# A change to a kernel

A Trainium2 kernel in Tile. Each change is traced through the code before it is run; then its result is given, and at the end why.

## The inputs

From the reference program:

~~~python
D_MODEL = 1024
BATCH = 1
SEQ = 512
DEPTH = 1
CHUNK = 64
N_ATTN_HEADS = 8
HEAD_DIM = 64
D_ATTN = N_ATTN_HEADS * HEAD_DIM
D_LRU = D_MODEL - D_ATTN
N_LRU_BLOCKS = 8
LRU_BLOCK = D_LRU // N_LRU_BLOCKS
CONV_WIDTH = 4
LRU_C = 8.0
N_IDX_HEADS = 8
IDX_DIM = 64
TOPK_MAX = 256
Q_BLOCK = 128
NUM_BUCKETS = 32
MAX_DISTANCE = 128
D_FF = 2816
N_MOD = 9
EPS = 1e-6
SPLIT_SIZES = (D_ATTN, D_ATTN, D_ATTN, N_IDX_HEADS * IDX_DIM, IDX_DIM, N_IDX_HEADS, D_LRU, D_LRU)
D_IN = sum(SPLIT_SIZES)
kernel_name = "hymba_dsa_rglru_macaron_block"
_drawn_inputs = setup_inputs
def setup_inputs(seed: int = 0) -> dict:
    key = jax.random.key(seed)
    ks = jax.random.split(key, 40)
    f32 = jnp.float32
    def nrm(k, shape, scale):
        return jax.random.normal(k, shape, f32) * scale
    def gain(k, shape):
        return 1.0 + 0.1 * jax.random.normal(k, shape, f32)
    L, D = DEPTH, D_MODEL
    a0 = jax.random.uniform(ks[20], (L, D_LRU), f32, 0.9, 0.999)
    a_base = a0 ** (1.0 / LRU_C)
    lru_lambda = jnp.log(a_base) - jnp.log1p(-a_base)
    return {
        "x": nrm(ks[0], (BATCH, SEQ, D), 1.0),
        "c": nrm(ks[1], (BATCH, D), 1.0),
        "w_ada": nrm(ks[2], (L, D, N_MOD * D), 0.5 * D ** -0.5),
        "b_ada": nrm(ks[3], (L, N_MOD * D), 0.02),
        "ffn1_pre_g": gain(ks[4], (L, D)),
        "ffn1_post_g": gain(ks[5], (L, D)),
        "ffn1_w_gate": nrm(ks[6], (L, D, D_FF), D ** -0.5),
        "ffn1_w_up": nrm(ks[7], (L, D, D_FF), D ** -0.5),
        "ffn1_w_down": nrm(ks[8], (L, D_FF, D), D_FF ** -0.5),
        "mix_pre_g": gain(ks[9], (L, D)),
        "mix_post_g": gain(ks[10], (L, D)),
        "w_in": nrm(ks[11], (L, D, D_IN), D ** -0.5),
        "rel_bias": nrm(ks[12], (NUM_BUCKETS, N_ATTN_HEADS), 0.5),
        "lru_conv_w": nrm(ks[13], (L, CONV_WIDTH, D_LRU), CONV_WIDTH ** -0.5),
        "lru_conv_b": nrm(ks[14], (L, D_LRU), 0.02),
        "lru_w_a": nrm(ks[15], (L, N_LRU_BLOCKS, LRU_BLOCK, LRU_BLOCK), LRU_BLOCK ** -0.5),
        "lru_b_a": nrm(ks[16], (L, D_LRU), 0.02),
        "lru_w_i": nrm(ks[17], (L, N_LRU_BLOCKS, LRU_BLOCK, LRU_BLOCK), LRU_BLOCK ** -0.5),
        "lru_b_i": nrm(ks[18], (L, D_LRU), 0.02),
        "lru_lambda": lru_lambda,
        "attn_out_g": gain(ks[21], (L, D_ATTN)),
        "lru_out_g": gain(ks[22], (L, D_LRU)),
        "w_out": nrm(ks[23], (L, D, D), D ** -0.5),
        "ffn2_pre_g": gain(ks[24], (L, D)),
        "ffn2_post_g": gain(ks[25], (L, D)),
        "ffn2_w_gate": nrm(ks[26], (L, D, D_FF), D ** -0.5),
        "ffn2_w_up": nrm(ks[27], (L, D, D_FF), D ** -0.5),
        "ffn2_w_down": nrm(ks[28], (L, D_FF, D), D_FF ** -0.5),
    }
def setup_inputs(seed=0):
    import zlib
    import numpy as np
    out = dict(_drawn_inputs(seed))
    spreads = {}
    factors = {'ffn1_post_g': 2.82,
     'lru_conv_b': 4.772,
     'lru_b_a': 64.0,
     'lru_b_i': 64.0,
     'attn_out_g': 2.692,
     'ffn2_pre_g': 2.874,
     'ffn2_post_g': 3.955,
     'lru_w_a': 3.559,
     'lru_out_g': 4.956}
    for name, (base, spread) in spreads.items():
        noise = np.random.default_rng([zlib.crc32(name.encode()), seed]).standard_normal(out[name].shape)
        drawn = base * np.exp(spread * noise) if base else spread * noise
        out[name] = __import__('jax').numpy.asarray(drawn.astype(out[name].dtype))
    for name, factor in factors.items():
        out[name] = (out[name] * factor).astype(out[name].dtype)
    return out
~~~

## The kernel

This version passes the check below. Parts that the changes do not touch are left out, as marked.

~~~python
import concourse.bass as bass
from concourse import mybir
# ... lines 3 to 8 stand in the diff
PSUM = bass.MemoryType.PSUM
P = 128
S = 512
D = 1024
ND = D // P
FF = 2816
THIRDS = ((0, 7), (7, 14), (14, 22))
NH = 8
TOPK = 128
EPS = 1e-6
NEG = -3.0e38
MASKED = -1.0e30
RAW = 3
RING = 6
AHEAD = 4
NSTART = 3
NHALF = 10
COLS = {}
_at = 0
for _name, _n in (("c", 8), ("b_ada", 72), ("g1pre", 8), ("g1post", 8), ("gmpre", 8), ("gmpost", 8),
                  ("g2pre", 8), ("g2post", 8), ("gattn", 4), ("glru", 4), ("convw", 16), ("convb", 4),
                  ("b_a", 4), ("b_i", 4), ("lam", 4)):
# ... lines 31 to 37 stand in the diff
    def __init__(self, src, shape, lo):
        self.src, self.shape, self.lo_eng = src, shape, lo
        self.uses = 0
        self.raw = self.hi = self.lo = None
class Item:
    def __init__(self, us, fn, load=None):
        self.us, self.fn, self.load = us, fn, load
        if load is not None:
            load.uses += 1
class Blocks:
    def __init__(self, tiles):
        self.tiles = tiles
    def __getitem__(self, k):
        return self.tiles[k // 4][:, k % 4]
    def pair(self, e, tok=FULL):
        return self.tiles[e // 2][:, 2 * (e % 2):2 * (e % 2) + 2, tok]
def two(ap):
    return ap.unsqueeze(1).to_broadcast([P, 2, ap.shape[1]])
class Build:
    def __init__(self, tc, pools, ins, out):
        self.tc, self.nc = tc, tc.nc
        (self.const, self.blkp, self.ring, self.work, self.small, self.psum, self.dram) = pools
        self.i = ins
        self.out = out
        self.items = []
# ... lines 63 to 74 stand in the diff
        return self.work.tile([P, 2, 256], F32, name=name, tag="w2")
    def bank(self, tag):
        return self.psum.tile([P, S], F32, name=tag, tag=tag, bufs={"mm": 4, "wo": 2, "aux": 2}[tag])
# ... lines 78 to 80 left out
    def aux(self):
        return self.bank("aux")
    def col(self, name, k=0, n=1):
        a = COLS[name] + k
        return self.cols[:, a:a + n]
    def add_bg(self, gen, rate=1.0, first=False):
        self.bg.append([gen, 0.0, rate, first])
        return gen
    def step(self, e):
        if e[3]:
            with self.tc.high_priority():
                return next(e[0])
        return next(e[0])
# ... lines 94 to 102 left out
    def drain(self, gen):
        for e in list(self.bg):
            if e[0] is gen:
                try:
                    while True:
# ... lines 108 to 113 stand in the diff
    def feed_dma(self):
        while self.nd < len(self.order) and self.waiting < RAW:
            l = self.order[self.nd]
            l.raw = self.ring.tile([P] + list(l.shape), F32, name="raw", tag="raw", bufs=RAW)
# ... lines 118 to 120 left out
    def split(self, l):
        nc = self.nc
        l.hi = self.ring.tile([P] + list(l.shape), F32R, name="hi", tag="hi", bufs=RING)
        l.lo = self.ring.tile([P] + list(l.shape), F32R, name="lo", tag="lo", bufs=RING)
        nc.scalar.activation(l.hi, l.raw, AF.Copy)
        eng = nc.gpsimd if l.lo_eng == "pool" else nc.vector
        eng.tensor_tensor(l.lo, l.raw, l.hi.bitcast(F32), op=ALU.subtract)
# ... lines 128 to 135 left out
    def run(self):
# ... lines 137 to 142 left out
        done = 0
        for it in self.items:
            if it.load is None:
                it.fn()
            else:
                done = max(done, pos[id(it.load)])
# ... lines 149 to 153 left out
            self.tick(it.us)
    def add(self, us, fn, load=None):
        self.items.append(Item(us, fn, load))
# ... lines 157 to 162 stand in the diff
                    loads[k] = make(k)
                def fn(l, k=k, half=half):
# ... lines 165 to 171 stand in the diff
        for q, kt in enumerate(kts):
# ... lines 173 to 198 stand in the diff
            nc.tensor.transpose(pb[:, c * P:(c + 1) * P], s3[:, c:c + 1].to_broadcast([P, P]), self.ident)
        r = self.w2("rf") if n == 4 else self.small.tile([P, 256], F32, name="r", tag="r", bufs=2)
        nc.scalar.activation(r[:, :n * P], pb[:, :n * P], AF.Copy)
        res.append(r)
        yield 0.6
# ... lines 204 to 209 left out
        nc.gpsimd.tensor_scalar(h32, u, gamma, 0.0 if beta is None else beta, op0=ALU.mult, op1=ALU.add)
    def make_h(self, x, r, hi, lo, gamma, beta, eng=None):
# ... lines 212 to 215 left out
        nc.vector.tensor_tensor(lo, h32, hi.bitcast(F32), op=ALU.subtract)
# ... lines 217 to 222 left out
        nc.vector.tensor_tensor(lo, h32, hi.bitcast(F32), op=ALU.subtract)
    def square_pair(self, st, src, eng):
        nc = self.nc
        first = "sum" not in st
        sq = self.sum_tile() if first else self.w2p("sq")
# ... lines 228 to 231 left out
            eng.tensor_tensor(st["sum"], st["sum"], sq, op=ALU.add)
    def sum_tile(self):
        return self.small.tile([P, 2, 256], F32, name="ssum", tag="ssum", bufs=3)
    def square_one(self, st, k, src, eng):
        nc = self.nc
        if k == 0:
            st["sum"] = self.sum_tile()
        part = st["sum"][:, k % 2]
        if k < 2:
            nc.scalar.activation(part, src, AF.Square)
        else:
# ... lines 243 to 258 stand in the diff
                for j in range(2):
                    nc.gpsimd.tensor_scalar(z[:, j], t[:, j], a[:, 2 * e + j:2 * e + j + 1], 0.0, op0=ALU.mult, op1=ALU.add)
                nc.gpsimd.tensor_tensor(x, x, z, op=ALU.add)
# ... lines 262 to 267 left out
            if hs is None:
                nc.sync.dma_start(self.out[:, 2 * e:2 * e + 2, tok], x)
            else:
                self.square_pair(st2, x, nc.vector)
# ... lines 272 to 281 stand in the diff
            yield 1.3
    def mod_chain(self, w, acc, k0, n):
        nc = self.nc
        for k in range(n):
# ... lines 286 to 288 left out
            else:
                nc.vector.scalar_tensor_tensor(acc, w[:, k], ck, acc, op0=ALU.mult, op1=ALU.add)
    def mod_task(self):
        nc = self.nc
        ng = 14
# ... lines 294 to 300 stand in the diff
        yield 3.0
        acc = {}
        for g in range(ng + 1):
# ... lines 304 to 317 left out
        pt = self.aux()
# ... lines 319 to 333 left out
    def m(self, j):
        return self.modc[:, 8 * j:8 * j + 8]
    def start(self):
# ... lines 337 to 340 left out
        w0 = [None] * ND
        groups = ((0,), (1,), (2, 3), (4, 5), (6, 7))
# ... lines 343 to 354 stand in the diff
            w0[k] = Load(self.i["w0"][k], (6, P), "pool")
            w0[k].raw = self.ring.tile([P, 6, P], F32, name="raw", tag="raw", bufs=RAW)
            nc.sync.dma_start(w0[k].raw, w0[k].src)
# ... lines 358 to 364 stand in the diff
        fetch_w(0)
        fetch(1)
# ... lines 367 to 369 left out
        self.eps = c.tile([P, 1], F32, name="eps")
        nc.vector.memset(self.eps, EPS)
        self.modc = c.tile([P, 72], F32, name="modc")
        self.cs = c.tile([P, 8], F32, name="cs")
# ... lines 374 to 380 stand in the diff
            k, n = g[0], 256 * len(g)
            accs[k] = self.small.tile([P, 512], F32, name="macc", tag="macc", bufs=2)
            step = 8 // len(wa[k])
            for e, w in enumerate(wa[k]):
                self.mod_chain(w, accs[k][:, :n], e * step, step)
        for d in range(ND):
            sq = self.w2("sq")
            nc.scalar.activation(sq, self.X[d], AF.Square)
            if d == 0:
                total = sq
            else:
                nc.vector.tensor_tensor(total, total, sq, op=ALU.add)
        res = []
        for _ in self.rstd_steps(total.unsqueeze(1), 1, 4, D, res):
# ... lines 395 to 437 left out
    def first_product(self, ps, l, j, k):
        hi, lo = self.h
# ... lines 440 to 443 left out
    def act_tile(self, f, pg, pu, tok):
# ... lines 445 to 448 left out
        nc.vector.tensor_tensor(a[:, :n], pu[:, :n], sg[:, :n], op=ALU.mult)
        hi, lo = self.act[0][f][:, tok], self.act[1][f][:, tok]
        nc.scalar.activation(hi, a[:, :n], AF.Copy)
        nc.vector.tensor_tensor(lo, a[:, :n], hi.bitcast(F32), op=ALU.subtract)
# ... lines 453 to 464 stand in the diff
                    new_act(f0)
                    ps = self.mm()
                    self.product(ps, l, self.h, FULL, range(8))
                    state[j] = ps
# ... lines 469 to 471 left out
            for j in range(2):
                lo = "pool" if first and f0 == 0 and j else "dve"
                self.add(5.2, one(j), Load(gu[f - (NSTART if first else 0), j], (8, P), lo))
        def gate_up_half(k):
            f, j = divmod(k, 2)
            def fn(l, half, tok):
                new_act(0)
                ps = self.mm()
                self.product(ps[:, :256], l, self.h, tok, range(8))
                state[f, j, half] = ps
                if (f, 1 - j, half) in state:
                    self.act_tile(f, state[f, 0, half], state[f, 1, half], tok)
            return fn
        def down(t, d, nf):
            def fn(l):
                ps = self.mm()
# ... lines 488 to 494 stand in the diff
            self.add(0.65 * nf, fn, Load(downs[t][d], (nf, P), "dve"))
        for t, (f0, f1) in enumerate(THIRDS):
            nf = f1 - f0
            fs = range(f0, f1)
            if t == 0 and first:
                def st():
                    new_act(0)
                    self.start()
                    self.add_bg(self.mod_task(), 0.75)
# ... lines 504 to 511 stand in the diff
            if t < 2:
                for d in range(ND):
                    down(t, d, nf)
            else:
# ... lines 516 to 546 stand in the diff
                self.tick(50.0)
        self.add(0.0, fn)
class Mixer:
    def __init__(self, b):
        self.b, self.nc = b, b.nc
    def plan(self):
# ... lines 553 to 559 left out
        def load(n, lo="pool"):
            return Load(win[index[n]], (8, P), lo)
        early = [("k", 0), ("k", 1), ("k", 2), ("k", 3), ("q", 0)] + names[:5]
        def half_piece(n):
            def fn(l, half, tok):
                if n == early[0] and half == 0:
                    self.setup()
                ps = b.mm()
# ... lines 568 to 582 stand in the diff
                if j == 0:
                    vb.extend(b.bank("mm") for _ in range(4))
                for t in range(4):
                    tk = slice(t * P, (t + 1) * P)
                    for q in range(2):
                        kt = 2 * j + q
                        nc.tensor.matmul(vb[t], b.h[0][kt][:, tk], l.hi[:, q], start=(kt == 0), stop=False)
# ... lines 590 to 622 stand in the diff
        self.nid = c.tile([P, P], BF16, name="nid")
# ... lines 624 to 639 stand in the diff
        kind, j = n
        if kind == "qi":
            nc.scalar.activation(self.qi[:, j, tok], ps, AF.Copy)
            if half and j == 0:
                self.index_task_ = b.add_bg(self.index_task(), 2.0)
        elif kind == "kw":
            if half == 0:
                self.widx = b.w2("widx")
            nc.scalar.activation(self.widx[0:8, tok], ps[0:8], AF.Copy)
            nc.scalar.activation(self.kidx[64:128, tok], ps[64:128], AF.Copy)
# ... lines 650 to 656 stand in the diff
            nc.scalar.activation(self.gl[j], ps, AF.Copy)
            if j == 0:
                self.lru_task_ = b.add_bg(self.lru_task(), 0.8)
        elif kind == "k":
            nc.scalar.activation(self.k[:, j, tok], ps, AF.Copy)
        elif kind == "q":
            nc.scalar.activation(self.q[:, j, tok], ps, AF.Copy, scale=0.125)
# ... lines 664 to 671 stand in the diff
        nc.scalar.activation(t[2], t[1], AF.Exp)
        nc.vector.tensor_scalar(t[1], t[2], 2.0, None, op0=ALU.add)
        nc.vector.reciprocal(t[3], t[1])
        nc.vector.tensor_tensor(t[1], t[2], t[3], op=ALU.mult)
        nc.vector.tensor_tensor(t[2], t[1], t[1], op=ALU.mult)
        yield 1.0
        n = 9
        nc.vector.memset(t[3], 1.0 / (2 * n + 1))
        for k in range(n - 1, -1, -1):
            nc.vector.tensor_tensor(t[4], t[3], t[2], op=ALU.mult)
            nc.vector.tensor_scalar(t[3], t[4], 1.0 / (2 * k + 1), None, op0=ALU.add)
            if k % 3 == 0:
                yield 0.5
        nc.vector.tensor_tensor(t[4], t[3], t[1], op=ALU.mult)
        nc.vector.tensor_scalar(t[0], t[0], 0.0, None, op0=ALU.max)
        nc.vector.scalar_tensor_tensor(t[3], t[4], 2.0, t[0], op0=ALU.mult, op1=ALU.add)
        nc.vector.tensor_scalar(self.c4, t[3], 4.0, None, op0=ALU.mult)
        nc.vector.tensor_scalar(self.nc4, t[3], -4.0, None, op0=ALU.mult)
        nc.vector.tensor_scalar(self.bgate, b.col("b_a", 0, 8), 0.5, None, op0=ALU.mult)
# ... lines 691 to 697 stand in the diff
        yield 2.0
        for q in range(2):
            pt = b.aux()
# ... lines 701 to 710 left out
    def index_task(self):
        b, nc = self.b, self.nc
        yield 1.5
        pt = b.aux()
        for i in range(4):
# ... lines 716 to 824 stand in the diff
            nc.vector.reciprocal(rs, sm)
            nc.gpsimd.tensor_scalar(lg, lg, rs, 0.0, op0=ALU.mult, op1=ALU.add)
            self.soft[u, e] = lg
    def turned(self, u):
# ... lines 829 to 831 left out
        for e in range(2):
            lg = self.soft.pop((u, e))
# ... lines 834 to 836 left out
            pt = b.w2("pt")
# ... lines 838 to 845 left out
        ps = b.aux()
# ... lines 847 to 853 left out
    def attention_step(self, s):
        b = self.b
        with b.tc.high_priority():
# ... lines 857 to 860 left out
                if s >= 1 and s + 1 < len(UNITS):
                    self.load_bias(s + 1)
# ... lines 863 to 872 stand in the diff
        tok = HALVES[half]
        st, res = {}, []
# ... lines 875 to 885 stand in the diff
            tc.tile_pool(name="ring", bufs=1) as ring, tc.tile_pool(name="work", bufs=6) as work, \
            tc.tile_pool(name="small", bufs=4) as small, tc.tile_pool(name="psum", bufs=1, space=PSUM) as psum, \
            tc.tile_pool(name="dram", bufs=1, space=bass.MemoryType.DRAM) as dram, \
# ... lines 889 to 912 left out
    wa = a["w_ada"][0]
    first = wa[:, :2048].reshape(8, P, 2, 8, P)
# ... lines 915 to 918 left out
        gu = np.stack([tiles(a[f"ffn{w}_w_gate"][0]), tiles(a[f"ffn{w}_w_up"][0])], axis=1)
# ... lines 920 to 928 left out
    qi, ki, wx = wi[:, 1536:2048], wi[:, 2048:2112], wi[:, 2112:2120]
    xl, gl = wi[:, 2120:2632], wi[:, 2632:3144]
    kw = np.concatenate([wx, np.zeros((D, 56), np.float32), ki], axis=1)
    xg = np.stack([tiles(xl), tiles(gl)], axis=1).reshape(8, P, 8, P)
    o["win"] = np.concatenate([tiles(qi), tiles(kw), xg, tiles(k), tiles(q)], axis=0)
    o["wv"] = v.reshape(4, 2, P, S).transpose(0, 2, 1, 3)
    o["wout"] = tiles(a["w_out"][0])
    lw = np.zeros((P, 8, P), np.float32)
    for which, name in enumerate(("lru_w_a", "lru_w_i")):
# ... lines 938 to 951 left out
    nf = np.maximum(n, 1).astype(np.float32)
# ... lines 953 to 973 left out
~~~

## The check

Each version is built for the chip and then run in the instruction-level simulator with its race detector on. The run must end, and the outputs must be finite and agree with the reference within bounds. A version can fail by a data race, a semaphore race, a deadlock, NaN or inf, wrong values, a read of memory that it has not written, or a refusal by the build. The simulator fills memory that was never written with NaN and refuses most reads of bytes that still belong to an earlier tile. Tile gives a tile its slot at its first write; tiles of one tag take their slots in the order in which the code first writes them, while other ready work may be reordered; a deadlock over slots is found when the kernel is built.

## Change 1, to the kernel above

~~~diff
--- before.py
+++ after.py
@@ -3,6 +3,7 @@
 F32 = mybir.dt.float32
 F32R = mybir.dt.float32r
 BF16 = mybir.dt.bfloat16
+I32 = mybir.dt.int32
 AF = mybir.ActivationFunctionType
 ALU = mybir.AluOpType
 AX = mybir.AxisListType
@@ -31,7 +32,7 @@
     COLS[_name] = _at
     _at += _n
 NCOLS = _at
-SLOTS = {"X": 2, "h": 4, "act": 4, "Y": 2, "wa": 2}
+XS, HS, AS, YS, WS = ("x0", "x1"), ("h0", "h1", "h2", "h3"), ("a0", "a1", "a2", "a3"), ("y0", "y1"), ("w0", "w1")
 HALVES = (slice(0, 256), slice(256, 512))
 FULL = slice(0, 512)
 class Load:
@@ -63,12 +64,13 @@
         self.bg = []
         self.pending = {}
         self.turn = 0
-    def blk(self, name, tag, dtype=F32, shape=(P, 4, S)):
-        return self.blkp.tile(list(shape), dtype, name=name, tag=tag, bufs=SLOTS[tag])
-    def big(self, name, tag, dtype=F32):
-        return Blocks([self.blk(f"{name}{j}", tag, dtype) for j in range(2)])
-    def split_pair(self, name, tag):
-        return (self.big(name + "hi", tag, F32R), self.big(name + "lo", tag, F32R))
+        self.mixed = False
+    def blk(self, name, slot, dtype=F32, shape=(P, 4, S)):
+        return self.blkp.tile(list(shape), dtype, name=name, tag=slot, bufs=1)
+    def big(self, name, slots, dtype=F32):
+        return Blocks([self.blk(f"{name}{j}", slots[j], dtype) for j in range(2)])
+    def split_pair(self, name, slots):
+        return (self.big(name + "hi", slots[:2], F32R), self.big(name + "lo", slots[2:], F32R))
     def w2(self, name):
         return self.work.tile([P, S], F32, name=name, tag="w2")
     def w2p(self, name):
@@ -108,6 +110,11 @@
                         self.step(e)
                 except StopIteration:
                     self.bg.remove(e)
+    def drain_until(self, gen, done):
+        for e in list(self.bg):
+            if e[0] is gen:
+                while not done():
+                    self.step(e)
     def need(self, key):
         for g in self.pending.pop(key, []):
             self.drain(g)
@@ -157,6 +164,7 @@
     def halves(self, make, fns, us, key=None):
         n = len(fns)
         loads = [make(k) for k in range(n)]
+        items = ([], [])
         for half in range(2):
             for k in range(n) if half == 0 else range(n - 1, -1, -1):
                 if half and n - 1 - k >= RING - 1:
@@ -165,7 +173,8 @@
                     if key is not None:
                         self.need((key, half))
                     fns[k](l, half, HALVES[half])
-                self.add(us, fn, loads[k])
+                items[half].append(Item(us, fn, loads[k]))
+        return items
     def product(self, ps, l, x, tok, kts):
         xh, xl = x
         n = len(kts)
@@ -173,26 +182,32 @@
             self.nc.tensor.matmul(ps, l.hi[:, kt], xh[kt][:, tok], start=(q == 0), stop=False)
             self.nc.tensor.matmul(ps, l.hi[:, kt], xl[kt][:, tok], start=False, stop=False)
             self.nc.tensor.matmul(ps, l.lo[:, kt], xh[kt][:, tok], start=False, stop=(q == n - 1))
-    def rstd_steps(self, ssum, e, n, width, res):
+    def rstd_steps(self, ssum, e, n, width, res, vector=False):
         nc = self.nc
         pt = self.aux()
         for j in range(e):
             for c in range(n):
                 o = (j * n + c) * P
                 nc.tensor.transpose(pt[:, o:o + P], ssum[:, j, c * P:(c + 1) * P], self.ident)
-        s = self.small.tile([P, 4], F32, name="s", tag="s4")
+        s, s3 = [self.small.tile([P, 4], F32, name="s", tag="s4")[:, :n] for _ in range(2)]
         if e == 1:
-            nc.vector.tensor_reduce(s[:, :n], pt[:, :n * P].rearrange("p (c k) -> p c k", k=P), axis=AX.X, op=ALU.add)
+            nc.vector.tensor_reduce(s, pt[:, :n * P].rearrange("p (c k) -> p c k", k=P), axis=AX.X, op=ALU.add)
         else:
-            nc.vector.tensor_reduce(s[:, :n], pt[:, :e * n * P].rearrange("p (e c k) -> p c e k", e=e, k=P), axis=AX.XY,
-                                    op=ALU.add)
-        yield from self.rstd_spread(s, n, width, res)
-    def rstd_spread(self, s, n, width, res):
-        nc = self.nc
-        s2 = self.small.tile([P, 4], F32, name="s2", tag="s4")
-        nc.scalar.activation(s2[:, :n], s[:, :n], AF.Sqrt, bias=self.eps, scale=1.0 / width)
-        s3 = self.small.tile([P, 4], F32, name="s3", tag="s4")
-        nc.vector.reciprocal(s3[:, :n], s2[:, :n])
+            nc.vector.tensor_reduce(s, pt[:, :e * n * P].rearrange("p (e c k) -> p c e k", e=e, k=P), axis=AX.XY, op=ALU.add)
+        if vector:
+            t, m = [self.small.tile([P, 4], F32, name="s", tag="s4")[:, :n] for _ in range(2)]
+            nc.vector.tensor_scalar(s, s, 1.0 / width, EPS, op0=ALU.mult, op1=ALU.add)
+            nc.vector.tensor_scalar(m.bitcast(I32), s.bitcast(I32), 1, None, op0=ALU.logical_shift_right)
+            nc.vector.tensor_scalar(s3.bitcast(I32), m.bitcast(I32), -1.0, 1597463174.0, op0=ALU.mult, op1=ALU.add)
+            nc.vector.tensor_scalar(s, s, -0.5, None, op0=ALU.mult)
+            for _ in range(4):
+                nc.vector.tensor_tensor(t, s3, s3, op=ALU.mult)
+                nc.vector.tensor_tensor(t, t, s, op=ALU.mult)
+                nc.vector.scalar_tensor_tensor(s3, t, 1.5, s3, op0=ALU.add, op1=ALU.mult)
+        else:
+            s2 = self.small.tile([P, 4], F32, name="s", tag="s4")[:, :n]
+            nc.scalar.activation(s2, s, AF.Sqrt, bias=self.eps, scale=1.0 / width)
+            nc.vector.reciprocal(s3, s2)
         yield 1.8
         pb = self.aux()
         for c in range(n):
@@ -243,16 +258,16 @@
             sq = self.w2("sq")
             nc.scalar.activation(sq[:, :256], src, AF.Square)
             eng.tensor_tensor(part, part, sq[:, :256], op=ALU.add)
-    def boundary(self, half, st, a, gamma, beta, hs):
+    def boundary(self, half, st, ypair, a, gamma, beta, hs, mixer):
         nc = self.nc
         tok = HALVES[half]
         yield 0.8
         res = []
-        yield from self.rstd_steps(st["sum"], 2, 2, D, res)
+        yield from self.rstd_steps(st["sum"], 2, 2, D, res, mixer)
         r = res[0]
         st2 = {}
         for e in range(4):
-            x, y = self.X.pair(e, tok), self.Y.pair(e, tok)
+            x, y = self.X.pair(e, tok), ypair(e)
             if hs is None and half and e == 3:
                 t, z = self.w2p("t"), self.w2p("z")
                 nc.gpsimd.tensor_tensor(t, y, two(r), op=ALU.mult)
@@ -272,10 +287,16 @@
             yield 2.0
         if hs is None:
             return
+        if not mixer:
+            for j in range(2):
+                nc.gpsimd.dma_start(self.xd[:, 4 * j:4 * j + 4, tok], self.X.tiles[j][:, :, tok])
         yield 0.8
         res = []
-        yield from self.rstd_steps(st2["sum"], 2, 2, D, res)
+        yield from self.rstd_steps(st2["sum"], 2, 2, D, res, mixer)
         r = res[0]
+        while mixer and not self.mixed:
+            yield 1.0
+        self.h = hs = hs()
         for e in range(4):
             self.make_h_pair(self.X.pair(e, tok), r, hs[0].pair(e, tok), hs[1].pair(e, tok),
                              gamma[:, 2 * e:2 * e + 2], beta[:, 2 * e:2 * e + 2])
@@ -294,7 +315,7 @@
         ws = {}
         def fetch(g):
             if g < ng:
-                ws[g] = [self.blk("wa", "wa", shape=(P, 4, 512)) for _ in range(2)]
+                ws[g] = [self.blk("wa", WS[e], shape=(P, 4, 512)) for e in range(2)]
                 for e in range(2):
                     nc.sync.dma_start(ws[g][e], self.i["wa1"][g, e])
         fetch(0)
@@ -343,12 +364,12 @@
         wa = {}
         def fetch(k):
             if k < 2:
-                wa[k] = [self.blk("wa", "act", shape=(P, 8, 256))]
+                wa[k] = [self.blk("wa", AS[k], shape=(P, 8, 256))]
                 for e in range(2):
                     nc.sync.dma_start(wa[k][0][:, 4 * e:4 * e + 4], self.i["wa0"][k][:, 4 * e:4 * e + 4])
             else:
                 g = groups.index((k, k + 1)) - 2
-                wa[k] = [self.blk("wa", ("act", "Y", "wa")[g], shape=(P, 4, 512)) for _ in range(2)]
+                wa[k] = [self.blk("wa", (AS[2:], YS, WS)[g][e], shape=(P, 4, 512)) for e in range(2)]
                 for e in range(2):
                     nc.sync.dma_start(wa[k][e], self.i["wa2"][g, e])
         def fetch_w(k):
@@ -358,7 +379,8 @@
             self.waiting += 1
         self.ident = c.tile([P, P], F32, name="ident")
         nc.sync.dma_start(self.ident, self.i["ident"])
-        self.X = self.big("X", "X")
+        self.X = self.big("X", XS)
+        self.xd = self.dram.tile([P, ND, S], F32, name="xd")
         for q in range(ND):
             nc.sync.dma_start(self.X[q], self.i["x"][:, q])
         fetch(0)
@@ -374,7 +396,7 @@
         nc.scalar.activation(self.cs, self.col("c", 0, 8), AF.Silu)
         warm = c.tile([P, 1], F32, name="warm")
         nc.scalar.activation(warm, self.cs[:, 0:1], AF.Sqrt, scale=0.0, bias=self.eps)
-        self.h = self.split_pair("h", "h")
+        self.h = self.split_pair("h", HS)
         hi, lo = self.h
         accs = {}
         def chain(g):
@@ -453,12 +475,12 @@
     def ffn(self, w, a, gamma, beta, first):
         nc = self.nc
         gu, downs = self.i["gu" + w], [self.i[f"dn{w}{t}"] for t in range(3)]
-        tag = "act" if first else "h"
+        slots = AS if first else HS
         state = {}
         def new_act(f):
             if state.get("third") != f:
                 state["third"] = f
-                self.act = self.split_pair("a", tag)
+                self.act = self.split_pair("a", slots)
         def gate_up(f, f0):
             def one(j):
                 def fn(l):
@@ -488,7 +510,7 @@
                 self.product(ps, l, self.act, FULL, range(nf))
                 if t == 0:
                     if d == 0:
-                        self.Y = self.big("Y", "Y")
+                        self.Y = self.big("Y", YS)
                     nc.scalar.activation(self.Y[d], ps, AF.Copy)
                 else:
                     nc.vector.tensor_tensor(self.Y[d], self.Y[d], ps, op=ALU.add)
@@ -504,8 +526,9 @@
                 self.add(3.0, st)
                 fs = range(NSTART, f1)
             elif t == 0:
-                self.halves(lambda k: Load(gu[k // 2, k % 2], (8, P), ("dve", "pool")[k % 2]),
-                            [gate_up_half(k) for k in range(NHALF)], 2.6, "h")
+                first_half, second_half = self.halves(lambda k: Load(gu[k // 2, k % 2], (8, P), ("dve", "pool")[k % 2]),
+                                                      [gate_up_half(k) for k in range(NHALF)], 2.6, "h")
+                self.items += first_half + second_half
                 fs = range(NHALF // 2, f1)
             for f in fs:
                 gate_up(f, f0)
@@ -516,31 +539,33 @@
                 def evac(ps, d, k, half, tok, st):
                     nc.vector.tensor_tensor(self.Y[d][:, tok], self.Y[d][:, tok], ps[:, :256], op=ALU.add)
                     self.square_one(st, k, self.Y[d][:, tok], nc.vector if k >= 6 else nc.gpsimd)
-                self.last_products(lambda d: Load(downs[2][d], (nf, P), ("dve", "pool")[d % 2]), lambda: self.act, range(nf),
-                                   0.325 * nf, evac, a, gamma, beta, "h" if first else None)
-    def last_products(self, load, x, kts, us, evac, a, gamma, beta, tag, key=None, bank=None):
+                def y(half):
+                    return lambda e: self.Y.pair(e, HALVES[half])
+                first_half, second_half = self.last_products(
+                    lambda d: Load(downs[2][d], (nf, P), ("dve", "pool")[d % 2]), lambda: self.act, (range(nf),) * 2,
+                    0.325 * nf, evac, y, a, gamma, beta, HS if first else None)
+                self.items += first_half + second_half
+    def last_products(self, load, x, kts, us, evac, y, a, gamma, beta, slots, key=None, bank=None):
         state = {}
         def piece(d):
             def fn(l, half, tok):
                 st = state.setdefault(half, {"n": 0})
                 ps = self.bank(bank) if bank else self.mm()
-                self.product(ps[:, :256], l, x(), tok, kts)
+                self.product(ps[:, :256], l, x(), tok, kts[half])
                 evac(ps, d, st["n"], half, tok, st)
                 st["n"] += 1
                 if st["n"] == ND:
-                    if tag is None:
-                        self.add_bg(self.boundary(half, st, a(), None, None, None), first=True)
+                    if slots is None:
+                        self.add_bg(self.boundary(half, st, y(half), a(), None, None, None, False), first=True)
                         return
-                    if half == 0:
-                        state["h"] = self.split_pair("h", tag)
-                    g = self.boundary(half, st, a(), gamma(), beta(), state["h"])
+                    def hs():
+                        if "h" not in state:
+                            state["h"] = self.split_pair("h", slots)
+                        return state["h"]
+                    g = self.boundary(half, st, y(half), a(), gamma(), beta(), hs, key is not None)
                     self.pending["h", half] = [self.add_bg(g, first=True)]
-                    if half:
-                        self.h = state["h"]
-                    else:
-                        self.h_next = state["h"]
             return fn
-        self.halves(load, [piece(d) for d in range(ND)], us, key)
+        return self.halves(load, [piece(d) for d in range(ND)], us, key)
     def finish(self):
         def fn():
             while self.bg:
@@ -568,15 +593,17 @@
                 b.product(ps[:, :256], l, b.h, tok, range(8))
                 self.evac(n, ps[:, :256], half, tok)
             return fn
-        b.halves(lambda k: load(early[k], ("dve", "pool")[k % 2]), [half_piece(n) for n in early], 2.6, "h")
+        first_half, second_half = b.halves(lambda k: load(early[k], ("dve", "pool")[k % 2]),
+                                           [half_piece(n) for n in early], 2.6, "h")
+        b.items += first_half + second_half
         def whole(n, bank=None):
             def fn(l):
                 ps = b.bank(bank) if bank else b.mm()
                 b.product(ps, l, b.h, FULL, range(8))
                 self.evac(n, ps, 1, FULL)
             b.add(5.2, fn, load(n))
-        for j in (1, 2, 3):
-            whole(("q", j))
+        for n in MIDDLE:
+            whole(n, "wo" if n[0] in "xg" else None)
         vb = []
         def value_piece(j):
             def fn(l):
@@ -590,33 +617,44 @@
                         nc.tensor.matmul(vb[t], b.h[1][kt][:, tk], l.hi[:, q], start=False, stop=False)
                         nc.tensor.matmul(vb[t], b.h[0][kt][:, tk], l.lo[:, q], start=False, stop=(kt == 7))
                 if j == 3:
-                    self.v = b.blk("v", "wa")
+                    self.v = b.blk("v", "y0")
                     for t in range(4):
                         nc.scalar.activation(self.v[:, t], vb[t], AF.Copy)
             b.add(5.2, fn, Load(wv[j], (2, S), "pool"))
         for j in range(4):
             value_piece(j)
+        def evac(ps, d, k, half, tok, st):
+            if k == 0:
+                self.y[half] = b.blk("yh", ("a0", "a2")[half], shape=(P, ND, 256))
+                if half == 0:
+                    b.X = b.big("X", ("x0", "a3"))
+                    for hf in range(2):
+                        for q in range(2):
+                            nc.gpsimd.dma_start(b.X.tiles[q][:, :, HALVES[hf]], b.xd[:, 4 * q:4 * q + 4, HALVES[hf]])
+            nc.scalar.activation(self.y[half][:, d], ps[:, :256], AF.Copy)
+            b.square_one(st, k, ps[:, :256], nc.vector if k >= 6 else nc.gpsimd)
+        self.y = {}
+        def y(half):
+            return lambda e: self.y[half][:, 2 * e:2 * e + 2]
+        first_half, second_half = b.last_products(
+            lambda d: Load(b.i["wout"][d], (8, P), ("dve", "pool")[d % 2]), lambda: self.mg,
+            ((0, 1, 2, 3, 4, 5, 6, 7), (4, 5, 6, 7, 0, 1, 2, 3)), 2.6, evac, y,
+            lambda: b.m(5), lambda: b.m(7), lambda: b.m(6), ("w0", "a1", "w1", "x1"), key="mg", bank="wo")
         b.add(0.0, self.attention_start)
-        rest = [(kind, j) for j in range(4) for kind in ("x", "g")]
         for s in range(len(UNITS) + 2):
             def fn(s=s):
                 self.attention_step(s)
             b.add(1.0 + 0.6 * (UNITS[min(s, len(UNITS) - 1)][0] + 1), fn)
-            if s < len(rest):
-                whole(rest[s], "wo")
+            if s < len(LATE):
+                whole(LATE[s], "wo")
+            if s >= 10:
+                b.items.append(first_half.pop(0))
         b.add(0.0, self.attention_end)
-        def evac(ps, d, k, half, tok, st):
-            if half == 0 and k == 0:
-                b.Y = b.big("Y", "Y")
-            nc.scalar.activation(b.Y[d][:, tok], ps[:, :256], AF.Copy)
-            b.square_one(st, k, ps[:, :256], nc.vector if k >= 6 else nc.gpsimd)
-        b.last_products(lambda d: Load(b.i["wout"][d], (8, P), ("dve", "pool")[d % 2]), lambda: self.mg,
-                        (4, 5, 6, 7, 0, 1, 2, 3), 2.6, evac,
-                        lambda: b.m(5), lambda: b.m(7), lambda: b.m(6), "act", key="mg", bank="wo")
+        b.items += second_half
     def setup(self):
         b, nc = self.b, self.nc
         c = b.const
-        self.qi = b.blk("qi", "wa")
+        self.qi = b.blk("qi", "w0")
         self.wcol = c.tile([P, 4, 8], F32, name="wcol")
         self.wblk = c.tile([P, 8, P], F32, name="wblk")
         nc.gpsimd.dma_start(self.wblk, b.i["lruw"])
@@ -624,16 +662,17 @@
         nc.gpsimd.dma_start(self.nid, b.i["nident"])
         self.eq = [c.tile([P, P * (i + 1)], BF16, name=f"eq{i}") for i in range(4)]
         nc.gpsimd.dma_start(self.eq[0], b.i["mask0"])
-        sc, self.wk = [b.blk(n, "act", shape=(P, 2048)) for n in ("sc", "wk")]
-        self.sc, self.kidx, self.spare = sc[:, :1152], sc[:, 1152:1664], sc[:, 2047:2048]
+        idx = b.blk("idx", "a0", shape=(P, 2048))
+        self.sc = {1: idx[:, 0:256], 2: idx[:, 512:896], 3: idx[:, 0:512]}
+        self.wk, self.kidx = idx[:, 1024:1536], idx[:, 1536:2048]
         self.c4 = c.tile([P, 4], F32, name="c4")
         self.nc4 = c.tile([P, 4], F32, name="nc4")
         self.bgate = c.tile([P, 8], F32, name="bgate")
-        self.after = nc.vector.memset(self.spare, 0.0).ins
-        self.k = b.blk("k", "Y")
-        self.q = b.blk("q", "Y")
+        self.topped = 0
+        self.k = b.blk("k", "w1")
+        self.q = b.blk("q", "a2")
         self.xl, self.gl = {}, {}
-        b.add_bg(self.lam_task(), 0.2)
+        self.mg = None
         b.add_bg(self.bias_task(), 0.2)
     def evac(self, n, ps, half, tok):
         b, nc = self.b, self.nc
@@ -650,7 +689,9 @@
             if half:
                 nc.gpsimd.dma_start(self.kidx[0:64], self.kidx[64:128])
         elif kind == "x":
-            self.xl[j] = b.blk("arena", "act")
+            if j == 0:
+                self.lam_task_ = b.add_bg(self.lam_task(), 0.2)
+            self.xl[j] = b.blk("arena", ("x0", "x1", "a3", "x0")[j])
             nc.scalar.activation(self.xl[j][:, 0], ps, AF.Copy)
         elif kind == "g":
             self.gl[j] = self.xl[j][:, 1]
@@ -664,8 +705,7 @@
     def lam_task(self):
         b, nc = self.b, self.nc
         lam = b.const.tile([P, 4], F32, name="lamc")
-        with b.tc.issue_after(self.after):
-            nc.vector.tensor_copy(lam, b.col("lam", 0, 4))
+        nc.vector.tensor_copy(lam, b.col("lam", 0, 4))
         t = [b.const.tile([P, 4], F32, name=f"lt{k}") for k in range(5)]
         nc.vector.tensor_scalar(t[0], lam, -1.0, None, op0=ALU.mult)
         nc.vector.tensor_tensor(t[1], t[0], lam, op=ALU.min)
@@ -691,7 +731,7 @@
         yield 0.5
     def bias_task(self):
         b, nc = self.b, self.nc
-        t5 = b.blk("t5", "act", shape=(P, 2048))
+        t5 = b.blk("t5", "y0", shape=(P, 2048))
         oh, rb, tv = t5[0:32, 0:640], t5[0:32, 640:648], t5[0:8, 704:1344]
         nc.gpsimd.dma_start(oh, b.i["onehot"])
         nc.gpsimd.dma_start(rb, b.i["rel"])
@@ -716,109 +756,131 @@
             nc.tensor.transpose(pt[:, i * 8:(i + 1) * 8], self.widx[0:8, i * P:(i + 1) * P], b.ident[0:8, 0:8])
         nc.vector.tensor_scalar(self.wcol, pt[:, :32].rearrange("p (i h) -> p i h", h=8), 8.0 ** -0.5, None, op0=ALU.mult)
         yield 1.5
-        off = {1: 0, 2: 256, 3: 640}
-        for i in (1, 2, 3):
-            n = P * (i + 1)
-            sc, wk = self.sc[:, off[i]:off[i] + n], self.wk[:, off[i]:off[i] + n]
-            for h in range(NH):
-                rows = slice(64 * (h % 2), 64 * (h % 2) + 64)
-                ps = b.aux()
-                nc.tensor.matmul(ps[:, :n], self.qi[rows, h // 2, i * P:(i + 1) * P], self.kidx[rows, :n],
-                                 start=True, stop=True)
-                rl = b.w2("rl")
-                nc.scalar.activation(rl[:, :n], ps[:, :n], AF.Relu, scale=0.125)
-                w = self.wcol[:, i, h:h + 1]
-                if h == 0:
-                    nc.vector.tensor_scalar(sc, rl[:, :n], w, None, op0=ALU.mult)
+        yield from self.scores(1)
+        yield from self.scores(2)
+        yield from self.top(1)
+        yield from self.scores(3)
+        yield from self.top(2)
+        yield from self.top(3)
+    def scores(self, i):
+        b, nc = self.b, self.nc
+        n = P * (i + 1)
+        sc = self.sc[i]
+        for h in range(NH):
+            rows = slice(64 * (h % 2), 64 * (h % 2) + 64)
+            ps = b.aux()
+            nc.tensor.matmul(ps[:, :n], self.qi[rows, h // 2, i * P:(i + 1) * P], self.kidx[rows, :n], start=True, stop=True)
+            rl = b.w2("rl")
+            nc.scalar.activation(rl[:, :n], ps[:, :n], AF.Relu, scale=0.125)
+            w = self.wcol[:, i, h:h + 1]
+            if h == 0:
+                nc.vector.tensor_scalar(sc, rl[:, :n], w, None, op0=ALU.mult)
+            else:
+                nc.vector.scalar_tensor_tensor(sc, rl[:, :n], w, sc, op0=ALU.mult, op1=ALU.add)
+            yield 0.4 + n / 512.0
+        nc.vector.memset(sc[0:64, n - 64:n], NEG)
+    def top(self, i):
+        b, nc = self.b, self.nc
+        n = P * (i + 1)
+        sc, wk = self.sc[i], self.wk[:, :n]
+        for rnd in range(TOPK // 8):
+            m8 = b.small.tile([P, 8], F32, name="m8", tag="m8", bufs=4)
+            src = sc if rnd == 0 else wk
+            nc.vector.max(out=m8, in_=src)
+            nc.vector.match_replace(out=wk, in_to_replace=m8, in_values=src, imm_value=NEG)
+            yield 0.2 + 1.2 * n / 512.0
+        nc.vector.tensor_tensor(self.eq[i], wk, sc, op=ALU.is_equal)
+        self.topped = i
+        yield 0.6
+    def lru_task(self):
+        b, nc = self.b, self.nc
+        self.lru = b.blk("lru", "w0")
+        total = b.small.tile([P, S], F32, name="lsum", tag="lsum", bufs=1)
+        for pair in range(2):
+            js = (2 * pair, 2 * pair + 1)
+            for j in js:
+                while j not in self.gl:
+                    yield 2.0
+                yield from self.gates(j)
+            for j in js:
+                x = self.xl[j][:, 0]
+                nc.scalar.activation(x, x, AF.Sqrt)
+            for j in js:
+                x, g, a, ri = (self.xl[j][:, q] for q in range(4))
+                nc.vector.scalar_tensor_tensor(ri, ri, 0.5, x, op0=ALU.mult, op1=ALU.mult)
+                nc.vector.tensor_tensor_scan(x, a, ri, 0.0, op0=ALU.mult, op1=ALU.add)
+                nc.vector.scalar_tensor_tensor(self.lru[:, j], x, 0.5, g, op0=ALU.mult, op1=ALU.mult)
+                if j == 0:
+                    nc.scalar.activation(total, self.lru[:, j], AF.Square)
                 else:
-                    nc.vector.scalar_tensor_tensor(sc, rl[:, :n], w, sc, op0=ALU.mult, op1=ALU.add)
-                yield 0.4 + n / 512.0
-            nc.vector.memset(sc[0:64, n - 64:n], NEG)
-            cost = 0.2 + 1.2 * n / 512.0
-            for rnd in range(TOPK // 8):
-                m8 = b.small.tile([P, 8], F32, name="m8", tag="m8", bufs=4)
-                src = sc if rnd == 0 else wk
-                nc.vector.max(out=m8, in_=src)
-                nc.vector.match_replace(out=wk, in_to_replace=m8, in_values=src, imm_value=NEG)
-                yield cost
-            nc.vector.tensor_tensor(self.eq[i], wk, sc, op=ALU.is_equal)
-            yield 0.6
-    def lru_task(self):
-        b, nc = self.b, self.nc
-        self.lru = b.blk("lru", "wa")
-        total = None
-        for j in range(4):
-            while j not in self.gl:
-                yield 2.0
-            ar = self.xl[j]
-            x, g, xc, ri = (ar[:, q] for q in range(4))
-            nc.vector.tensor_scalar(xc, x, b.col("convw", 12 + j), b.col("convb", j), op0=ALU.mult, op1=ALU.add)
-            for t in range(1, 4):
-                nc.vector.scalar_tensor_tensor(xc[:, t:], x[:, :S - t], b.col("convw", 4 * (3 - t) + j), xc[:, t:],
-                                               op0=ALU.mult, op1=ALU.add)
-            yield 3.0
-            for which, dst in ((0, x), (1, ri)):
-                ps = b.aux()
-                nc.tensor.matmul(ps, self.wblk[:, 2 * j + which], xc, start=True, stop=True)
-                nc.scalar.activation(dst, ps, AF.Tanh, scale=0.5, bias=self.bgate[:, 4 * which + j:4 * which + j + 1])
-                yield 1.0
-            c4, nc4 = self.c4[:, j:j + 1], self.nc4[:, j:j + 1]
-            a, th, a2, g3 = b.w2("a"), b.w2("th"), b.w2("a2"), b.w2("g3")
-            nc.scalar.activation(a, x, AF.Exp, scale=nc4, bias=nc4)
-            nc.scalar.activation(th, x, AF.Tanh, scale=c4, bias=c4)
-            nc.scalar.activation(a2, a, AF.Square)
-            nc.vector.scalar_tensor_tensor(th, a2, 1.0, th, op0=ALU.add, op1=ALU.mult)
-            nc.vector.scalar_tensor_tensor(ri, ri, 1.0, xc, op0=ALU.add, op1=ALU.mult)
-            nc.scalar.activation(g3, g, AF.Square)
-            nc.vector.tensor_scalar(g3, g3, 0.044715, 1.0, op0=ALU.mult, op1=ALU.add)
-            nc.vector.tensor_tensor(g3, g3, g, op=ALU.mult)
-            nc.scalar.activation(g3, g3, AF.Tanh, scale=0.7978845608028654)
-            nc.scalar.activation(th, th, AF.Sqrt)
-            yield 4.0
-            nc.vector.scalar_tensor_tensor(ri, ri, 0.5, th, op0=ALU.mult, op1=ALU.mult)
-            nc.vector.tensor_tensor_scan(x, a, ri, 0.0, op0=ALU.mult, op1=ALU.add)
-            nc.vector.scalar_tensor_tensor(g, g3, 1.0, g, op0=ALU.add, op1=ALU.mult)
-            nc.vector.scalar_tensor_tensor(self.lru[:, j], x, 0.5, g, op0=ALU.mult, op1=ALU.mult)
-            if j == 0:
-                total = b.small.tile([P, S], F32, name="lsum", tag="lsum", bufs=1)
-                nc.scalar.activation(total, self.lru[:, j], AF.Square)
-            else:
-                sq = b.w2("sq")
-                nc.scalar.activation(sq, self.lru[:, j], AF.Square)
-                nc.vector.tensor_tensor(total, total, sq, op=ALU.add)
-            yield 3.0
+                    sq = b.w2("sq")
+                    nc.scalar.activation(sq, self.lru[:, j], AF.Square)
+                    nc.vector.tensor_tensor(total, total, sq, op=ALU.add)
+                yield 3.0
         res = []
-        yield from b.rstd_steps(total.unsqueeze(1), 1, 4, 512, res)
+        yield from b.rstd_steps(total.unsqueeze(1), 1, 4, 512, res, True)
+        while self.mg is None:
+            yield 1.0
         for j in range(4):
             b.make_h(self.lru[:, j], res[0], self.mg[0][4 + j], self.mg[1][4 + j], b.col("glru", j), None)
             yield 1.5
+    def gates(self, j):
+        b, nc = self.b, self.nc
+        b.drain(self.lam_task_)
+        x, g, xc, ri = (self.xl[j][:, q] for q in range(4))
+        nc.vector.tensor_scalar(xc, x, b.col("convw", 12 + j), b.col("convb", j), op0=ALU.mult, op1=ALU.add)
+        for t in range(1, 4):
+            nc.vector.scalar_tensor_tensor(xc[:, t:], x[:, :S - t], b.col("convw", 4 * (3 - t) + j), xc[:, t:],
+                                           op0=ALU.mult, op1=ALU.add)
+        yield 3.0
+        for which, dst in ((0, x), (1, ri)):
+            ps = b.aux()
+            nc.tensor.matmul(ps, self.wblk[:, 2 * j + which], xc, start=True, stop=True)
+            nc.scalar.activation(dst, ps, AF.Tanh, scale=0.5, bias=self.bgate[:, 4 * which + j:4 * which + j + 1])
+            yield 1.0
+        nc.vector.scalar_tensor_tensor(ri, ri, 1.0, xc, op0=ALU.add, op1=ALU.mult)
+        c4, nc4 = self.c4[:, j:j + 1], self.nc4[:, j:j + 1]
+        th, a2, g3 = b.w2("th"), b.w2("a2"), b.w2("g3")
+        nc.scalar.activation(xc, x, AF.Exp, scale=nc4, bias=nc4)
+        nc.scalar.activation(th, x, AF.Tanh, scale=c4, bias=c4)
+        nc.scalar.activation(a2, xc, AF.Square)
+        nc.vector.scalar_tensor_tensor(x, a2, 1.0, th, op0=ALU.add, op1=ALU.mult)
+        nc.scalar.activation(g3, g, AF.Square)
+        nc.vector.tensor_scalar(g3, g3, 0.044715, 1.0, op0=ALU.mult, op1=ALU.add)
+        nc.vector.tensor_tensor(g3, g3, g, op=ALU.mult)
+        nc.scalar.activation(g3, g3, AF.Tanh, scale=0.7978845608028654)
+        nc.vector.scalar_tensor_tensor(g, g3, 1.0, g, op0=ALU.add, op1=ALU.mult)
+        yield 4.0
     def attention_start(self):
-        b, nc = self.b, self.nc
-        b.drain(self.index_task_)
-        self.mg = b.split_pair("m", "h")
-        self.at = b.blk("at", "act")
-        self.lgs = b.blk("lgs", "act")
-        self.bring = b.blk("bring", "act")
-        self.soft, self.tr = {}, {}
+        b = self.b
+        both = b.blk("l0", "a1", shape=(P, 8, 256))
+        self.lgs, self.bring = both[:, 0:4], both[:, 4:8]
+        self.at = b.blk("at", "y1")
+        self.soft, self.tr, self.place = {}, {}, {}
         self.load_bias(0)
         self.load_bias(1)
     def load_bias(self, u):
         i, g = UNITS[u]
         n = P * (i + 1)
+        if u == 8:
+            self.lgs, self.bring = self.b.blk("lgs", "x1"), self.b.blk("bring", "a1")
+        self.place[u] = self.lgs, self.bring
         self.nc.sync.dma_start(self.bring[:, 2 * (u % 2):2 * (u % 2) + 2, :n],
                                self.skew[2 * g:2 * g + 2, :, S - n:].rearrange("h p j -> p h j"))
     def logits(self, u):
         b, nc = self.b, self.nc
         i, g = UNITS[u]
         n = P * (i + 1)
+        b.drain_until(self.index_task_, lambda: self.topped >= i)
+        lgs, bring = self.place[u]
         for e in range(2):
             rows = slice(64 * e, 64 * e + 64)
             ps = b.bank("mm")
             nc.tensor.matmul(ps[:, :n], self.q[rows, g, i * P:(i + 1) * P], self.k[rows, g, :n], start=True, stop=False)
             nc.tensor.matmul(ps[:, :n], self.nid, self.eq[i], start=False, stop=True)
-            lg = self.lgs[:, 2 * (u % 2) + e, :n]
+            lg = lgs[:, 2 * (u % 2) + e, :n]
             mx, nm, sm, rs = [b.small.tile([P, 1], F32, name="mx", tag="mx", bufs=12) for _ in range(4)]
-            nc.vector.tensor_tensor_reduce(lg, ps[:, :n], self.bring[:, 2 * (u % 2) + e, :n], 1.0, NEG,
+            nc.vector.tensor_tensor_reduce(lg, ps[:, :n], bring[:, 2 * (u % 2) + e, :n], 1.0, NEG,
                                            ALU.add, ALU.max, mx)
             nc.vector.tensor_scalar(nm, mx, -1.0, None, op0=ALU.mult)
             nc.scalar.activation(lg, lg, AF.Exp, bias=nm, accum_out=sm)
@@ -863,10 +925,11 @@
             if s >= 2:
                 self.values(s - 2)
         if s - 2 == 7:
-            self.norm_a = b.add_bg(self.attn_norm(0), first=True)
+            self.mg = b.split_pair("m", HS)
+            b.pending["mg", 0] = [self.lru_task_, b.add_bg(self.attn_norm(0), first=True)]
     def attention_end(self):
         b = self.b
-        b.pending["mg", 0] = [self.lru_task_, self.norm_a]
+        b.mixed = True
         b.pending["mg", 1] = [b.add_bg(self.attn_norm(1), first=True)]
     def attn_norm(self, half):
         b, nc = self.b, self.nc
@@ -875,11 +938,13 @@
         for e in range(2):
             b.square_pair(st, self.at[:, 2 * e:2 * e + 2, tok], nc.vector)
         yield 1.5
-        yield from b.rstd_steps(st["sum"], 2, 2, 512, res)
+        yield from b.rstd_steps(st["sum"], 2, 2, 512, res, True)
         for e in range(2):
             b.make_h_pair(self.at[:, 2 * e:2 * e + 2, tok], res[0], self.mg[0].pair(e, tok), self.mg[1].pair(e, tok),
                           b.col("gattn", 2 * e, 2), None)
             yield 1.3
+MIDDLE = [("x", 0), ("g", 0), ("x", 1), ("g", 1), ("q", 1), ("x", 2), ("g", 2), ("q", 2), ("q", 3), ("x", 3)]
+LATE = [("g", 3)]
 UNITS = [(i, g) for i in range(4) for g in range(4)]
 def hybrid_block(tc, ins, out):
     with tc.tile_pool(name="const", bufs=1) as const, tc.tile_pool(name="blk", bufs=1) as blkp, \
~~~

### Trace

1. Hunks in order.
   - `I32` is added. `SLOTS` becomes fourteen single-buffer tags, x0 to w1.
   - `blk`, `big` and `split_pair` take slot names. `drain_until` and `mixed` appear, and `halves` returns two item lists.
   - `rstd_steps` gains a VectorE inverse square root on tag `s4`.
   - `boundary` takes `ypair`, stores X to DRAM tile `xd`, and asks for h late through `hs()`.
   - `mod_task`, `start` and `ffn` name their slots. `last_products` takes `kts` per half.
   - Mixer: `MIDDLE` and `LATE` order the pieces. The first half of the output product runs inside attention steps 10 to 17.
   - `setup`, `lam_task`, `bias_task`, `index_task`, `lru_task` and attention get new slots and order.

2. Space. The old counts are 2+4+4+2+2 = 14 blocks; the new tags are also 14. Each is 4*512*4 = 8 KiB, as are (P, 8, 256) and (P, 2048). There is no growth. `xd` is in DRAM.

3. VectorE root. With v = mean + EPS, `m` is bits >> 1, and `s3` bits are 1597463174 - m. The Trainium skill's page on DVE scalar operands says raw-bit shifts are exact, while ordinary integer arithmetic goes through fp32. So the seed is off by perhaps a hundred units near 1e9, a relative error near 1e-5. It stays below 2^31. `s` becomes -0.5 v, and `(t + 1.5) * s3` is Newton's step, four times. The result is accurate. Slots: first writes go s, m, s3, t into 4 buffers, and m frees before t. A foreign `s3` held across `yield 1.8` leaves three, enough for s, m, s3, then t in m's place.

4. `s` and `s3` are requested before `s2` on the Sqrt path, but slots follow the first writes: s, s2, s3. This closes.

5. FFN1 boundary, half 1, against `t5` in y0. `bias_task` is added in `setup`, at the mixer's first piece. Its DMA into `t5` may be emitted before the boundary's e = 1 read of Y in y0. Does that cycle? `t5` waits for all Y accessors. Those need X, r and work tiles, none of which comes from `t5`. Its aux bank is asked for only after `yield 2.0` at rate 0.2, some three more 2.6 us ticks later, by which time the boundary has passed its Y reads. No cycle.

6. X and `xd`. `boundary` stores both tiles per half after the residual loop, for `not mixer` only. The final FFN returns earlier because `hs is None`. At step 10 `b.X = b.big("X", ("x0", "a3"))` loads four quarter pieces, together all 8 blocks and both halves. Every byte of the new X is loaded from a region already stored. `xl[0]` overwrites x0 only in `MIDDLE`, after `need(("h", 1))` drained the make_h reads.

7. w0: `qi`, then `lru`, then h. If `lru[:, 0]` were written in code before `scores(3)` reads `qi`, later `rl` tiles could sit behind an `sq` on tag w2, and that would be a cycle. The scheduler body of `tick` is left out; taking the rate as credit per microsecond, the index task starts in the second early half at rate 2.0. It collects about 31 by the end of that half and 10.4 per `MIDDLE` piece. Up to the end of `scores(3)` it costs 3 + 7.2 + 9.2 + 13.4 + 11.2 = 44. `lru_task` begins after the second `MIDDLE` piece, when about 52 is given, and writes `lru` only after two `gates` of 9 each. The order holds.

8. a0: `idx`, then `yh` half 0 at step 10. The whole index task costs about 85 against about 177 given by `attention_start`, so it is finished. Inside `idx`, `sc[3]` (0:512) covers `sc[1]`, but `top(1)` precedes `scores(3)`. `sc[2]` is 512:896, `wk` 1024:1536, `kidx` 1536:2048: disjoint.

9. Arenas: x0, x1, a3, x0. `xl[3]` waits for `xl[0]`, whose last read is in pair 0. Pair 0 needs `gl[0]` and `gl[1]`, plus aux, w2, the `lsum` tile and, for `lru`, w0 after the reads of `qi`; the blocked piece holds a `wo` bank, which pair 0 does not use. In `gates`, `ri` reads `xc` before `xc` takes the Exp, and both readers of `x` precede its overwrite. Pair order: a is block 2, the square root is in block 0, and the scan reads a and ri. The arithmetic matches the old form.

10. `b.drain(self.lam_task_)` inside a running background step removes an entry while `tick` may be walking the list. The lam entry stands before the LRU entry, so a plain walk or a copy has already passed it. The walk itself is in left-out lines, so this rests unclosed. The drain does put `c4`, `nc4` and `bgate` writes ahead of their readers.

11. Attention a1: `l0` (units 0 to 7, n at most 256), then `bring` at unit 8. `load_bias(8)` is emitted at step 7, before `turned(7)`. The DMA waits for `l0`; `logits(8)` waits for the DMA, holding two of four mm banks. `turned(7)` needs a w2 tile that no unit-8 instruction holds. The bank it uses is unprinted; if mm, two remain. `place[u]` keeps unit 7 on the old halves. No cycle is visible.

12. w2 holding. The LRU `rf` tile stays live until the last `make_h` of `lru_task`. Tile takes a slot from the free pool, so the other five serve attention.

13. `mg` in h0 to h3. The last reader of h is `LATE` at step 0, with the value pieces before it; `mg` is created at step 9. Half 0 of `at` is complete after `values(7)`. Step 10's `need(("mg", 0))` drains `lru_task_` and `attn_norm(0)`, so all eight blocks for tokens 0 to 255 exist for `kts[0]`. Steps 10 to 17 pop eight items, exactly ND. `attn_norm(1)` covers the second half.

14. Mixer h in w0, a1, w1, x1. Previous tenants are `lru`, `bring`, `k`, `lgs`. `while mixer and not self.mixed` holds `hs()` until after step 17, so all their readers are emitted. The boundary's `r` tiles and that of `attn_norm(1)` share two buffers, in the code order of their first writes. `ssum` has three buffers, for the half-0 sum, the norm's sum and the next; each frees after its transposes.

15. Second half: `yh` half 1 goes in a2 after `q`, whose last reader is unit 15. FFN2 act takes h0 to h3 after `mg`; Y takes y0 and y1 after `v` and `at`. X in x0 and a3 is not retaken. All in order.

16. Load order is built from `items`; the interleaved halves stay in the sequence the ring needs, and the reversed half reuses the last five loads with RING = 6.

17. Weighing. No fault is established. Riskiest is the single-slot handover in attention: `bring` in a1 behind `l0`, closed by `self.place[u] = self.lgs, self.bring` and by `turned(7)` not depending on unit 8. The late h in a1, w1 and x1 is closed by the `mixed` loop. Residual doubt lies in the unprinted `tick` and `turned`. The forecast is a pass.

Verdict before the run: it passes the check (chance of passing: 77 in 100).

### Result

The version passed the check.

## Why change 1 passed

A near version read memory that it had not written, or went out of bounds:

~~~text
RuntimeError: Attempt to read data for sbuf tensor bgate_3237 (id: 452) accessed memory that's uninitialized
~~~

From that version to this one:

~~~diff
--- before.py
+++ after.py
@@ -691,5 +691,5 @@
         elif kind == "x":
             if j == 0:
-                b.add_bg(self.lam_task(), 0.2)
+                self.lam_task_ = b.add_bg(self.lam_task(), 0.2)
             self.xl[j] = b.blk("arena", ("x0", "x1", "a3", "x0")[j])
             nc.scalar.activation(self.xl[j][:, 0], ps, AF.Copy)
@@ -827,4 +827,5 @@
     def gates(self, j):
         b, nc = self.b, self.nc
+        b.drain(self.lam_task_)
         x, g, xc, ri = (self.xl[j][:, q] for q in range(4))
         nc.vector.tensor_scalar(xc, x, b.col("convw", 12 + j), b.col("convb", j), op0=ALU.mult, op1=ALU.add)
~~~

The easiest place to break is the late start of `lam_task`. Before the change, `setup` started it at the first early piece, which left at least 20 half pieces of 2.6 and seven pieces of 5.2 before any LRU work. Now it starts at the evacuation of `("x", 0)`, still at rate 0.2. `lru_task` starts one 5.2 piece later at rate 0.8.

`lam_task` yields 1.0 and then three times 0.5 before writing `self.bgate`: 2.5, or 12.5 of piece time at its rate. `gates` yields 3.0 before the Tanh that takes `bias=self.bgate[...]`: 3.75, so about 8.95 after the start of `lam_task`. This assumes that credit is piece time multiplied by rate; `tick` is not printed. The read would then be emitted before the write. Tile orders accesses by the code's order, so it cannot put a later write ahead of an earlier read.

The line `b.drain(self.lam_task_)` at the head of `gates` runs the task to its end first, so `c4`, `nc4` and `bgate` are all written. Without it, and without the stored handle, the near version stopped on `bgate_3237` "accessed memory that's uninitialized". The message names the tensor; its only printed reader is that Tanh. The rule that decides it comes from the message and the stated check: memory read must already have been written.

On a chip. No chip run of this version is shown, and a pass in the simulator leaves that open.

The trace in hindsight. The forecast was right. Step 10 decided it: the drain puts "`c4`, `nc4` and `bgate` writes ahead of their readers". It did not work out that the rates alone would let the read come first, and step 17 ranked the a1 handover as riskiest instead.

Recounted: 44 up to the end of `scores(3)`, 85.2 for the whole index task against 176.8 given, and eight items in steps 10 to 17.

Steps 5, 7, 8 and 10 rested on the unprinted `tick`, steps 7 and 8 also on the unprinted `names`, step 11 on the left-out lines of `turned` and `attention_step`, and step 16 on those of `run`. The pass settles in the simulator that the drain inside a running task and the a1 handover do no damage.

To carry over. When a background task that fills constants is started later, compare its rate and yields up to the write with those of the reading task up to the read, and look for a drain that places the write first in the code.
